# MoE tail: the last item's rows are added on chip by a one-hot matmul instead of a DRAM scatter, with an earlier reload of the accumulator

A Trainium2 kernel in raw Bass, reviewed for correctness before it was run.

## The reference

~~~python
import jax, jax.numpy as jnp
from jax import lax
import numpy as np
D_MODEL = 1024
BATCH = 1
SEQ = 512
DEPTH = 1
CHUNK = 64
MEM_LEN = 256
MIX_DIM = D_MODEL
GLA_HEADS = 4
GLA_DV = MIX_DIM // 2 // GLA_HEADS
GLA_DK = GLA_DV // 2
GLA_GATE_RANK = 16
GLA_TAU = 16.0
SB_HEADS = 8
SB_HD = MIX_DIM // 2 // SB_HEADS
SB_BLOCK = 128
MEM_HEADS = 4
MEM_HD = D_MODEL // MEM_HEADS
N_EXPERTS = 32
TOP_K = 4
D_EXPERT = D_MODEL
SWIGLU_LIMIT = 7.0
SWIGLU_ALPHA = 1.702
EXPERT_BLOCK = 128
EPS = 1e-5
Q_G = GLA_HEADS * GLA_DK
V_G = GLA_HEADS * GLA_DV
SB_W = SB_HEADS * SB_HD
IN_SPLITS = (Q_G, Q_G, V_G, GLA_GATE_RANK, V_G, SB_W, SB_W, SB_W)
IN_DIM = sum(IN_SPLITS)
IN_OFFSETS = tuple(int(v) for v in np.cumsum(IN_SPLITS)[:-1])
kernel_name = "hybrid_gla_stickbreak_moe_block"
def rmsnorm(x, g):
    xf = x.astype(jnp.float32)
    y = xf * lax.rsqrt(jnp.mean(xf * xf, axis=-1, keepdims=True) + EPS)
    return (y * g.astype(jnp.float32)).astype(x.dtype)
def gla_group(q, k, v, log_a):
    B, S, H, dk = q.shape
    dv = v.shape[-1]
    nc = S // CHUNK
    qc = q.reshape(B, nc, CHUNK, H, dk)
    kc = k.astype(jnp.float32).reshape(B, nc, CHUNK, H, dk)
    vc = v.astype(jnp.float32).reshape(B, nc, CHUNK, H, dv)
    G = jnp.cumsum(log_a.astype(jnp.float32).reshape(B, nc, CHUNK, H, dk), axis=2)
    G_end = G[:, :, -1]
    k_dec = kc * jnp.exp(G_end[:, :, None] - G)
    U = jnp.einsum('bnshd,bnshv->bnhdv', k_dec, vc)
    decay = jnp.exp(G_end)
    def step(state, inp):
        d, u = inp
        state = d[..., None] * state + u
        return state, state
    init = jnp.zeros((B, H, dk, dv), jnp.float32)
    _, states = lax.scan(step, init, (jnp.moveaxis(decay, 1, 0), jnp.moveaxis(U, 1, 0)))
    states = jnp.moveaxis(states, 0, 1)
    o = jnp.einsum('bnthd,bnhdv->bnthv', qc.astype(jnp.float32), states)
    return o.reshape(B, S, H, dv).astype(q.dtype)
def stick_breaking_group(q, k, v):
    B, S, H, d = q.shape
    scale = d ** -0.5
    outs = []
    for i in range(S // SB_BLOCK):
        t0 = i * SB_BLOCK
        L = t0 + SB_BLOCK
        qb = q[:, t0:L]
        kb = k[:, :L]
        vb = v[:, :L].astype(jnp.float32)
        z = jnp.einsum('bthd,bshd->bhts', qb, kb).astype(jnp.float32) * scale
        t_pos = t0 + jnp.arange(SB_BLOCK)
        s_pos = jnp.arange(L)
        mask = s_pos[None, :] < t_pos[:, None]
        log_1mb = jnp.where(mask, jax.nn.log_sigmoid(-z), 0.0)
        suffix = lax.cumsum(log_1mb, axis=3, reverse=True) - log_1mb
        A = jnp.where(mask, jnp.exp(jax.nn.log_sigmoid(z) + suffix), 0.0)
        outs.append(jnp.einsum('bhts,bshd->bthd', A, vb))
    return jnp.concatenate(outs, axis=1).astype(q.dtype)
def memory_cross_attention(hq, m, w_mq, w_mk, w_mv, w_mo):
    B, S, _ = hq.shape
    M = m.shape[1]
    q = (hq @ w_mq).reshape(B, S, MEM_HEADS, MEM_HD)
    k = (m @ w_mk).reshape(B, M, MEM_HEADS, MEM_HD)
    v = (m @ w_mv).reshape(B, M, MEM_HEADS, MEM_HD)
    s = jnp.einsum('bthd,bmhd->bhtm', q, k).astype(jnp.float32) * (MEM_HD ** -0.5)
    p = jax.nn.softmax(s, axis=-1).astype(v.dtype)
    o = jnp.einsum('bhtm,bmhd->bthd', p, v).reshape(B, S, MEM_HEADS * MEM_HD)
    return o @ w_mo
def moe_ffn(h, w_router, b_router, w_gu, b_gu, w_down, b_down):
    B, S, D = h.shape
    N = B * S
    hf = h.reshape(N, D)
    logits = (hf @ w_router + b_router).astype(jnp.float32)
    top_vals, top_idx = lax.top_k(logits, TOP_K)
    gates = jax.nn.softmax(top_vals, axis=-1).astype(h.dtype)
    NK = N * TOP_K
    flat_e = top_idx.reshape(NK).astype(jnp.int32)
    flat_w = gates.reshape(NK)
    flat_tok = jnp.repeat(jnp.arange(N, dtype=jnp.int32), TOP_K)
    order = jnp.argsort(flat_e)
    sorted_e = flat_e[order]
    counts = jnp.bincount(flat_e, length=N_EXPERTS).astype(jnp.int32)
    padded = ((counts + EXPERT_BLOCK - 1) // EXPERT_BLOCK) * EXPERT_BLOCK
    pad_end = jnp.cumsum(padded)
    pad_start = pad_end - padded
    start = jnp.cumsum(counts) - counts
    rank = jnp.arange(NK, dtype=jnp.int32) - start[sorted_e]
    dest = pad_start[sorted_e] + rank
    n_blocks = -(-(NK + N_EXPERTS * (EXPERT_BLOCK - 1)) // EXPERT_BLOCK)
    M = n_blocks * EXPERT_BLOCK
    slot_tok = jnp.full((M,), N, jnp.int32).at[dest].set(flat_tok[order])
    slot_w = jnp.zeros((M,), h.dtype).at[dest].set(flat_w[order])
    block_start = jnp.arange(n_blocks, dtype=jnp.int32) * EXPERT_BLOCK
    block_expert = jnp.minimum(jnp.sum(block_start[:, None] >= pad_end[None, :], axis=1), N_EXPERTS - 1).astype(jnp.int32)
    h_pad = jnp.concatenate([hf, jnp.zeros((1, D), hf.dtype)], axis=0)
    xs = h_pad[slot_tok].reshape(n_blocks, EXPERT_BLOCK, D)
    def expert_block(args):
        xb, e = args
        gu = xb @ w_gu[e] + b_gu[e]
        gate, lin = gu[:, :D_EXPERT], gu[:, D_EXPERT:]
        gate = jnp.minimum(gate, SWIGLU_LIMIT)
        lin = jnp.clip(lin, -SWIGLU_LIMIT, SWIGLU_LIMIT)
        act = (lin + 1.0) * (gate * jax.nn.sigmoid(SWIGLU_ALPHA * gate))
        return act @ w_down[e] + b_down[e]
    ys = lax.map(expert_block, (xs, block_expert)).reshape(M, D) * slot_w[:, None]
    out = jax.ops.segment_sum(ys, slot_tok, num_segments=N + 1)[:N]
    return out.reshape(B, S, D)
def setup_inputs(seed: int = 0) -> dict:
    key = jax.random.key(seed)
    ks = jax.random.split(key, 24)
    def nrm(k, shape, scale):
        return jax.random.normal(k, shape, jnp.float32) * scale
    def gain(k, shape):
        return 1.0 + 0.05 * jax.random.normal(k, shape, jnp.float32)
    L = DEPTH
    return {
        'x': nrm(ks[0], (BATCH, SEQ, D_MODEL), 1.0),
        'mem': nrm(ks[1], (BATCH, MEM_LEN, D_MODEL), 1.0),
        'g_mix': gain(ks[2], (L, D_MODEL)),
        'w_in': nrm(ks[3], (L, D_MODEL, IN_DIM), D_MODEL ** -0.5),
        'w_gla_gate': nrm(ks[4], (L, GLA_GATE_RANK, Q_G), GLA_GATE_RANK ** -0.5),
        'b_gla_gate': nrm(ks[5], (L, Q_G), 0.5),
        'g_gla_head': gain(ks[6], (L, GLA_DV)),
        'w_out': nrm(ks[7], (L, MIX_DIM, D_MODEL), MIX_DIM ** -0.5),
        'g_mem_q': gain(ks[8], (L, D_MODEL)),
        'g_mem_kv': gain(ks[9], (L, D_MODEL)),
        'w_mq': nrm(ks[10], (L, D_MODEL, MEM_HEADS * MEM_HD), D_MODEL ** -0.5),
        'w_mk': nrm(ks[11], (L, D_MODEL, MEM_HEADS * MEM_HD), D_MODEL ** -0.5),
        'w_mv': nrm(ks[12], (L, D_MODEL, MEM_HEADS * MEM_HD), D_MODEL ** -0.5),
        'w_mo': nrm(ks[13], (L, MEM_HEADS * MEM_HD, D_MODEL), (MEM_HEADS * MEM_HD) ** -0.5),
        'g_ffn': gain(ks[14], (L, D_MODEL)),
        'w_router': nrm(ks[15], (L, D_MODEL, N_EXPERTS), D_MODEL ** -0.5),
        'b_router': nrm(ks[16], (L, N_EXPERTS), 0.01),
        'w_gu': nrm(ks[17], (L, N_EXPERTS, D_MODEL, 2 * D_EXPERT), D_MODEL ** -0.5),
        'b_gu': nrm(ks[18], (L, N_EXPERTS, 2 * D_EXPERT), 0.02),
        'w_down': nrm(ks[19], (L, N_EXPERTS, D_EXPERT, D_MODEL), D_EXPERT ** -0.5),
        'b_down': nrm(ks[20], (L, N_EXPERTS, D_MODEL), 0.02),
        'g_final': gain(ks[21], (D_MODEL,)),
    }
def reference(x, mem, g_mix, w_in, w_gla_gate, b_gla_gate, g_gla_head, w_out,
              g_mem_q, g_mem_kv, w_mq, w_mk, w_mv, w_mo,
              g_ffn, w_router, b_router, w_gu, b_gu, w_down, b_down, g_final):
    B, S, _ = x.shape
    for l in range(DEPTH):
        h = rmsnorm(x, g_mix[l])
        proj = h @ w_in[l]
        qg, kg, vg, glr, rg, qs, ks_, vs = jnp.split(proj, IN_OFFSETS, axis=-1)
        log_a = jax.nn.log_sigmoid((glr @ w_gla_gate[l] + b_gla_gate[l]).astype(jnp.float32)) / GLA_TAU
        o_gla = gla_group(qg.reshape(B, S, GLA_HEADS, GLA_DK) * (GLA_DK ** -0.5),
                          kg.reshape(B, S, GLA_HEADS, GLA_DK),
                          vg.reshape(B, S, GLA_HEADS, GLA_DV),
                          log_a.reshape(B, S, GLA_HEADS, GLA_DK))
        o_gla = rmsnorm(o_gla, g_gla_head[l]).reshape(B, S, V_G) * jax.nn.silu(rg)
        o_sb = stick_breaking_group(qs.reshape(B, S, SB_HEADS, SB_HD),
                                    ks_.reshape(B, S, SB_HEADS, SB_HD),
                                    vs.reshape(B, S, SB_HEADS, SB_HD)).reshape(B, S, SB_W)
        x = x + jnp.concatenate([o_gla, o_sb], axis=-1) @ w_out[l]
        x = x + memory_cross_attention(rmsnorm(x, g_mem_q[l]), rmsnorm(mem, g_mem_kv[l]),
                                       w_mq[l], w_mk[l], w_mv[l], w_mo[l])
        x = x + moe_ffn(rmsnorm(x, g_ffn[l]), w_router[l], b_router[l],
                        w_gu[l], b_gu[l], w_down[l], b_down[l])
    return rmsnorm(x, g_final)
_drawn_inputs = setup_inputs
def setup_inputs(seed=0):
    import zlib
    import numpy as np
    out = dict(_drawn_inputs(seed))
    spreads = {}
    factors = {'b_gu': 5.846, 'b_down': 6.682}
    for name, (base, spread) in spreads.items():
        noise = np.random.default_rng([zlib.crc32(name.encode()), seed]).standard_normal(out[name].shape)
        drawn = base * np.exp(spread * noise) if base else spread * noise
        out[name] = __import__('jax').numpy.asarray(drawn.astype(out[name].dtype))
    for name, factor in factors.items():
        out[name] = (out[name] * factor).astype(out[name].dtype)
    return out
~~~

## The kernel before

This version passed the check below.

Parts that the change does not touch are left out, as marked.

~~~python
from contextlib import ExitStack
import numpy as np
import concourse.bass as bass
from concourse import mybir
F32 = mybir.dt.float32
F32R = mybir.dt.float32r
I32 = mybir.dt.int32
U32 = mybir.dt.uint32
ALU = mybir.AluOpType
ACT = mybir.ActivationFunctionType
AX = mybir.AxisListType
P = 128
T = 512
TT = T // P
D = 1024
KT = D // P
M = 256
MT_ = M // P
EPS = 1e-5
GLA_CHUNK = 64
N_CHUNKS = T // GLA_CHUNK
TAU = 16.0
SB_HEADS = 8
MEM_HEADS = 4
E = 32
K = 4
C = 96
OVER = T // C
MAX_ITEMS = E + T * K // C
COLS = MAX_ITEMS + 1
PADS = C
LIMIT = 7.0
ALPHA = 1.702
QG, KG, VG, GLR, RG, QS, KS, VS = 0, 256, 512, 1024, 1040, 1552, 2064, 2576
# ... lines 35 to 50 left out
FILL = [
# ... lines 52 to 60 left out
DVE_FILL = {"kg", "gz", "U", "gT"}
# ... lines 62 to 117 left out
SB_SEG = [(0, 0, 0), (1, 0, 512), (2, 0, 896), (2, 256, 1152)]
SB_COLS = 1280
def build(nc, x, mem, g_mix, w_in, w_gla_gate, b_gla_gate, g_gla_head, w_out, g_mem_q, g_mem_kv,
          w_mq, w_mk, w_mv, w_mo, g_ffn, w_router, b_router, w_gu, b_gu, w_down, b_down, g_final, out):
    plan = plan_banks()
    rows_dram = nc.dram_tensor("rows_scratch", [T, D], F32).ap()
    acc_dram = nc.dram_tensor("acc_scratch", [T + PADS, D], F32).ap()
    with ExitStack() as ctx:
        def sb(name, shape, dt=F32):
            return ctx.enter_context(nc.sbuf_tensor(name, shape, dt))
        def sem(name):
            return ctx.enter_context(nc.semaphore(name))
# ... lines 130 to 133 left out
        X = sb("X", [P, TT, D])
        A = sb("A", [P, 4096])
        h_at = nc.sbuf_base
        H = sb("H", [P, KT, T])
        mix_at = nc.sbuf_base
        MIX = sb("MIX", [P, KT, T])
# ... lines 140 to 182 left out
        qg = QGb[:, :].rearrange("p (j t) -> p j t", j=2)
        state = STb[:, :].rearrange("p (c j d) -> p c j d", c=N_CHUNKS, j=2)
        gla_junk = MIX[:, 0, 0:P]
        mem_rows = VSb[:, :].rearrange("p (i d) -> p i d", i=MT_)
        mem_junk = STb[:, 0:D]
        kmT = RGb[:, :].rearrange("p (k m) -> p k m", k=KT)
        vm = STb[:, :].rearrange("p (i d) -> p i d", i=MT_)
        qmT = A[:, :].rearrange("p (j t) -> p j t", j=8)
        probs = scratch[:, 0:4096].rearrange("p (i h m) -> p i h m", i=TT, h=MEM_HEADS)
# ... lines 192 to 195 left out
        b_rt = QGb[0:E, 288:289]
        logitsT = STb[0:E, 0:T]
        logits = QGb[:, 320:448].rearrange("p (i e) -> p i e", i=TT)
        top_v = QGb[:, 448:480].rearrange("p (i k) -> p i k", i=TT)
# ... lines 200 to 228 left out
        oh_item = VGb[:, 1536:2048].rearrange("p (n e) -> p n e", n=16)
        earlier_e = RGb[:, 0:1024].rearrange("p (a b) -> p a b", a=E)
        over_m = RGb[:, 1024:2048].rearrange("p (a b) -> p a b", a=E)
        slot_gate = KDb[0:C, 0:COLS]
        acc_f = KDb[0:C, COLS:2 * COLS]
        acc_row = KDb[0:C, 108:108 + COLS].bitcast(I32)
        src_row = KDb[0:C, 164:164 + COLS].bitcast(I32)
        item_expert = KDb[:, 220:220 + 64].bitcast(I32)
        n_items_i = KDb[:, 284:285].bitcast(I32)
        last_item_i = KDb[:, 285:286].bitcast(I32)
        late_item_i = KDb[:, 289:290].bitcast(I32)
        gather_idx = KDb[0:C, 286:287].bitcast(I32)
        scatter_idx = KDb[0:C, 287:288].bitcast(I32)
        gate_cur = KDb[0:C, 288:289]
        gate_last = KDb[0:C, 290:291]
        bias_cur = KDb[:, 296:312]
        src_f = KDb[0:C, 320:320 + COLS]
        iota_c = KDb[:, 400:400 + C]
        x_rows = H[0:C, 0:2, :].rearrange("p a b -> p (a b)")
        y_rows = H[0:C, 2:4, :].rearrange("p a b -> p (a b)")
        g_fin = H[:, 4:6, :].rearrange("p a b -> p (a b)")
        fl = MIX[:, :, :].rearrange("p a b -> p (a b)")
        pick_rhs = fl[:, 0:32 * COLS].rearrange("p (n two m) -> p n two m", n=16, two=2)
        in_item = fl[:, 32 * COLS:48 * COLS].rearrange("p (n m) -> p n m", n=16)
        in_slot = STb[:, 512:512 + 16 * C].rearrange("p (n c) -> p n c", n=16)
        gate_h = fl[:, 0:384].rearrange("p (k c) -> p k c", k=4)
        sig_h = fl[:, 384:768].rearrange("p (k c) -> p k c", k=4)
        lin_h = fl[:, 768:1536].rearrange("p (k c) -> p k c", k=KT)
        xs_next = fl[:, 1536:2304].rearrange("p (k c) -> p k c", k=KT)
        xsT = fl[:, 2304:3072].rearrange("p (k c) -> p k c", k=KT)
        lin_rows = H[0:C, 6:8, :].rearrange("p a b -> p (a b)")
        ring_r = nc.alloc_sbuf_tensor_at("ring_split", [P, 6, 4096], F32R, offset=ring_at)
        H_hi = nc.alloc_sbuf_tensor_at("H_hi", [P, KT, T], F32R, offset=h_at)
        H_lo = nc.alloc_sbuf_tensor_at("H_lo", [P, KT, T], F32R, offset=x_at)
        w_glr_lo = nc.alloc_sbuf_tensor_at("w_glr_lo", [P, KT, 16], F32R, offset=glr_at)
        MIX_lo = nc.alloc_sbuf_tensor_at("MIX_lo", [P, KT, T], F32R, offset=mix_at)
        mT_hi = nc.alloc_sbuf_tensor_at("mT_hi", [P, KT, M], F32R, offset=vg_at)
        mT_lo = nc.alloc_sbuf_tensor_at("mT_lo", [P, KT, M], F32R, offset=q_at)
        w_hi = [nc.alloc_sbuf_tensor_at("w_hi_a", [P, 2, 2, D], F32R, offset=x_at + 4096 * 4),
                nc.alloc_sbuf_tensor_at("w_hi_x", [P, 2, 2, D], F32R, offset=x_at)]
        act_hi = nc.alloc_sbuf_tensor_at("act_hi", [P, KT, C], F32R, offset=v_at)
        act_lo = nc.alloc_sbuf_tensor_at("act_lo", [P, KT, C], F32R, offset=v_at + 768 * 4)
        xs_hi = nc.alloc_sbuf_tensor_at("xs_hi", [P, KT, C], F32R, offset=v_at + 1536 * 4)
        xs_lo = nc.alloc_sbuf_tensor_at("xs_lo", [P, KT, C], F32R, offset=v_at + 2304 * 4)
        psum = ctx.enter_context(nc.psum_tensor("psum", [P, 8, 512], F32))
        def bank(name):
            return psum[:, plan.bank[name], :]
        s_const = sem("constants_built")
        s_x = [sem(f"x_tile_loaded_{i}") for i in range(TT)]
        s_gain = sem("gain_rows_loaded")
        s_ghead = sem("gla_gain_loaded")
# ... lines 280 to 337 left out
        s_g0 = sem("gate_first_half_filled")
        s_gmin = sem("gate_half_clamped")
        s_sig = sem("gate_half_sigmoid_ready")
        s_linrow = sem("lin_rows_ready")
        s_lt = sem("lin_rows_transposed")
        s_ltt = sem("lin_transposes_taken")
        s_actf = sem("act_half_ready")
        s_acthi = sem("act_half_hi_ready")
        s_actlo = sem("act_half_lo_ready")
        s_xnext = sem("next_xT_ready")
        s_xhi = sem("xT_hi_ready")
        s_xlo = sem("xT_lo_ready")
        s_xs = sem("xT_in_place")
        s_gcur = sem("item_gate_column_ready")
        s_yrow = sem("item_y_rows_ready")
        s_sidx = sem("scatter_index_ready")
        s_scat = sem("item_rows_added")
        s_yfree = sem("item_y_rows_scattered")
        s_mstep = sem("item_dve_step")
        s_fss = sem("final_square_sum_ready")
        s_fout = sem("final_rows_ready")
        s_out = sem("output_stored")
        class Chain:
            def __init__(self, engine, semaphore):
                self.engine, self.sem, self.n = engine, semaphore, 0
            def inc(self, ins):
                self.n += 1
                ins.then_inc(self.sem, 1)
            def wait(self):
                self.engine.wait_ge(self.sem, self.n)
            def link(self, ins):
                self.inc(ins)
                self.wait()
        def wait_filled(eng, name):
            eng.wait_ge(s_full, plan.filled(name))
# ... lines 373 to 378 left out
        LOADS = [
            (0, cols(w_in, QS), None), (1, cols(w_in, KS), None), (2, cols(w_in, VS), None),
            (0, cols(w_in, QG), ("qs", 3)), (2, cols(w_in, VG), ("vs", 3)), (0, cols(w_in, RG), ("kg", 3)),
            (2, cols(w_out, 0), ("vg", 3)), (0, cols(w_out, 512), ("rg", 3)),
# ... lines 383 to 387 left out
        X_AGAIN = 8
        LOADED = [sum(s == l[0] for l in LOADS) for s in range(6)]
        SLOT_FREED = {0: ("y2", 3, 1), 1: ("y2", 3, 1), 2: ("y2", 3, 0), 3: ("y2", 3, 0),
                      4: ("oc", 3, 1), 5: ("oc", 3, 1)}
        SPLITS = {
            "q": (0, 1, 4, None), "k": (1, 1, 5, None), "v": (2, 1, 3, None),
            "qg": (0, 2, 1, ("ks", 3)), "vg": (2, 2, 3, ("vs", 3)), "rg": (0, 3, 1, ("kg", 3)),
            "out0": (2, 3, 3, ("vg", 3)), "out1": (0, 4, 1, ("rg", 3)),
# ... lines 396 to 400 left out
        SPLIT_ORDER = list(SPLITS)
# ... lines 402 to 405 left out
        HI_ORDER = ([("hT", k) for k in range(KT)] + [("glr",), ("mix", 4), ("mix", 5), ("mix", 6)]
# ... lines 407 to 433 left out
        def _(sp):
            for i in range(TT):
                sp.dma_start(X[:, i, :], x[0, i * P:(i + 1) * P, :]).then_inc(s_x[i], 16)
            for n, (s, src, after) in enumerate(LOADS):
                if n == X_AGAIN:
                    for i in range(TT):
                        wait_filled(sp, ("rg", 3))
                        sp.dma_start(X[:, i, :], x[0, i * P:(i + 1) * P, :]).then_inc(s_x[i], 16)
                if after is not None:
                    wait_filled(sp, after)
                sp.dma_start(slot(s), src).then_inc(s_w[s], 16)
# ... lines 445 to 471 left out
            with sp.Fori(2, n) as t:
                e = sp.value_load(item_expert[0:1, bass.ds(t, 1)], min_val=0, max_val=E - 1)
                d = sp.value_load(item_expert[0:1, bass.ds(t - 1, 1)], min_val=0, max_val=E - 1)
                for c in range(4):
                    sp.wait_ge(s_lused, 4 * t + c - 3)
                    load_lin(e, c)
                for c in range(4):
                    sp.wait_ge(s_items, 1)
                    sp.wait_ge(s_gused, 4 * t - 3 + c)
                    load_gate(e, c)
                    sp.wait_ge(s_dused, 4 * t - 3 + c)
                    load_down(d, c)
            d = sp.value_load(item_expert[0:1, bass.ds(m, 1)], min_val=0, max_val=E - 1)
            for c in range(4):
                sp.wait_ge(s_lused, 4 * m + c + 1)
                sp.dma_start(lin_w(c), down_rows(d, c)).then_inc(s_m[8 + c], 16)
            sp.wait_ge(s_scat, 16 * n)
            for i in range(TT):
                sp.dma_start(X[:, i, :], acc_dram[i * P:(i + 1) * P, :]).then_inc(s_x[i], 16)
            for i in range(TT):
                sp.wait_ge(s_fout, i + 1)
                sp.dma_start(out[0, i * P:(i + 1) * P, :], xn[:, i, :]).then_inc(s_out, 16)
            sp.wait_ge(s_out, 16 * TT)
        @block.tensor
        def _(pe):
            mm = nc.tensor.matmul
            def begin(name):
                b = plan.before[name]
                if b is not None:
                    wait_emptied(pe, b)
                return bank(name)
            def done(last):
                last.then_inc(s_full, 1)
            def contract_split(dst, lhs, rhs, order=range(KT), before_k=lambda n, k: None, last=True):
                for n, k in enumerate(order):
                    before_k(n, k)
                    for j, (a, b) in enumerate(((0, 0), (0, 1), (1, 0))):
                        ins = mm(dst, lhsT=lhs(a, k), rhs=rhs(b, k), start=n == 0 and j == 0,
                                 stop=n == KT - 1 and j == 2)
                return ins
# ... lines 512 to 679 left out
            pe.wait_ge(s_sba, SB_HEADS)
            def project_out(stage, i, half, name, order=tuple(range(KT)), before_k=lambda n, k: None):
                wait_split(name)
                b = begin((stage, i, half))
# ... lines 684 to 691 left out
            MIX_ORDER = (4, 5, 6, 0, 1, 2, 3, 7)
# ... lines 693 to 754 left out
            for h in range(MEM_HEADS):
                for mt in range(MT_):
                    wait_emptied(pe, ("pT", h, mt))
                for dt in range(2):
                    b = begin(("oc", h, dt))
                    for mt in range(MT_):
                        o = h * 256 + dt * P
                        last = mm(b, lhsT=vm[:, mt, o:o + P], rhs=probsT[:, h, mt, :],
                                  start=mt == 0, stop=mt == 1)
                    done(last)
            for i in range(TT):
                for half in range(2):
                    project_out("y2", i, half, ("mo0", "mo1")[half],
                                before_k=lambda n, f: wait_emptied(pe, ("oc", f // 2, f % 2)))
            transpose_rows("h3T", xn, 2 * TT, True)
            pe.wait_ge(s_route_w, 32)
            b = begin(("logitsT",))
            for k in range(KT):
                wait_emptied(pe, ("h3T", k))
                last = mm(b[0:E, :], lhsT=w_rt[:, k, :], rhs=H[:, k, :], start=k == 0, stop=k == KT - 1)
            done(last)
            wait_emptied(pe, ("logitsT",))
# ... lines 777 to 783 left out
            for i2 in range(TT):
                mm(b[:, i2 * E:(i2 + 1) * E], lhsT=before[:, :], rhs=picks[:, i2, :], start=i2 == 0,
                   stop=True, skip_group_check=True)
                last = mm(b[:, (i2 + 1) * E:(TT + 1) * E], lhsT=ones[:, :],
                          rhs=picks[:, i2, :].unsqueeze(1).broadcast_to([P, TT - i2, E]),
                          start=i2 == 0, stop=True, skip_group_check=True)
            done(last)
            pe.wait_ge(s_gatee, 1)
# ... lines 792 to 795 left out
            for i in range(TT):
                for half in range(2):
                    if (i, half) == (TT - 1, 1):
                        b = begin(("table",))
                        for n in range(TT * K):
                            if n % K == 0:
                                pe.wait_ge(s_onehot, n // K + 1)
                            last = mm(b[0:C, 0:2 * COLS], lhsT=in_slot[:, n, :],
                                      rhs=pick_rhs[:, n, :, :].rearrange("p two m -> p (two m)"),
                                      start=n == 0, stop=n == TT * K - 1)
                        done(last)
                    b = begin(("bd", i, half))
                    done(mm(b, lhsT=gate_eT[i * E:(i + 1) * E, :],
                            rhs=bdown[i * E:(i + 1) * E, half * 512:(half + 1) * 512],
                            start=True, stop=True))
            wait_emptied(pe, ("bd", 3, 1))
            G0, G1, L0, T0, Y0 = 0, 1, 2, 4, 6
            TERMS = ((0, 0), (0, 1), (1, 0))
            def item_transpose(t, to=T0):
                pe.wait_ge(s_xrow, 16 * t + 16)
                for k in range(KT):
                    last = nc.tensor.transpose(psum[:, to + k // 4, (k % 4) * C:(k % 4 + 1) * C],
                                               x_rows[:, k * P:(k + 1) * P], ident[0:C, 0:C])
                last.then_inc(s_xt, 1)
            def lin_transpose(t):
                pe.wait_ge(s_linrow, t + 1)
                pe.wait_ge(s_xnext, t + 1)
                for f in range(KT):
                    last = nc.tensor.transpose(psum[:, T0 + f // 4, (f % 4) * C:(f % 4 + 1) * C],
                                               lin_rows[:, f * P:(f + 1) * P], ident[0:C, 0:C])
                last.then_inc(s_lt, 1)
            def gate_block(dst, k, f, q):
                return mm(psum[:, dst, q * C:(q + 1) * C], lhsT=gate_w(k // 2)[:, k % 2, f * P:(f + 1) * P],
                          rhs=xsT[:, k, :], start=k == 0 and q == 0, stop=k == KT - 1,
                          skip_group_check=True)
            def lin_and_gate(t):
                pe.wait_ge(s_xlo, t + 1)
                if not isinstance(t, int) or t > 0:
                    pe.wait_ge(s_linrow, t)
                    pe.wait_ge(s_gmin, 2 * t - 1)
                for c in range(4):
                    pe.wait_ge(s_llo, 4 * t + c + 1)
                    for pos in range(12):
                        k2, n, half = pos // 6, pos // 2 % 3, pos % 2
                        k = 2 * c + k2
                        a, b = TERMS[n]
                        rows_ = (xs_lo if a else xs_hi)[:, k, :]
                        cols_ = (lin_lo(c) if b else chunk_hi(c))[:, k2, half * 512:half * 512 + 512]
                        x_last = mm(psum[0:C, L0 + half, :], lhsT=rows_, rhs=cols_, start=k == 0 and n == 0,
                                    stop=k == KT - 1 and n == 2, skip_group_check=True)
                        if pos == 0:
                            if c == 0:
# ... lines 848 to 855 left out
            def down_chunk(v, c, gate, lo=down_lo, to=Y0):
# ... lines 857 to 859 left out
                for pos in range(12):
                    k2, n, half = pos // 6, pos // 2 % 3, pos % 2
                    f = 2 * c + k2
                    a, b = TERMS[n]
                    rows_ = (act_lo if a else act_hi)[:, f, :]
                    cols_ = (lo(c) if b else chunk_hi(c))[:, k2, half * 512:half * 512 + 512]
                    x_last = mm(psum[0:C, to + half, :], lhsT=rows_, rhs=cols_, start=f == 0 and n == 0,
                                stop=f == KT - 1 and n == 2, skip_group_check=True)
                    if gate and pos < 8:
                        w_last = gate_block(G1, 2 * c + pos // 4, 4 + pos % 4, pos % 4)
                        if pos == 7:
                            w_last.then_inc(s_gused, 1)
                x_last.then_inc(s_dused, 1)
            def down_and_gate(t, transpose_next=True):
                pe.wait_ge(s_gmin, 2 * t)
                for c in range(4):
                    down_chunk(t, c, True)
                    if c == 0:
                        lin_transpose(t)
# ... lines 879 to 883 left out
            pe.sem_inc(s_dused, 4)
            item_transpose(0)
            lin_and_gate(0)
            for c in range(4):
                for q in range(8):
                    last = gate_block(G1, 2 * c + q // 4, 4 + q % 4, q % 4)
                last.then_inc(s_gused, 1)
            lin_transpose(0)
            lin_and_gate(1)
            with pe.Fori(1, m) as t:
                down_and_gate(t)
                lin_and_gate(t + 1)
            down_and_gate(m, transpose_next=False)
            for c in range(4):
                down_chunk(m + 1, c, False, lin_lo, L0)
        @block.scalar
        def _(act):
            ch = Chain(act, s_act)
            go = nc.scalar.activation
            nc.scalar.preload_act_table_set("natural_log_exp_and_others")
            for n, g in enumerate((g_mix, g_mem_q, g_mem_kv, g_ffn)):
                act.dma_start(gain_rows[n * KT:(n + 1) * KT, :],
                              g[0, :].rearrange("(k p) -> k p", p=P)).then_inc(s_gain, 16)
            def took(name, ins):
                assert plan.taker[name] == "act"
                ch_took[0] += 1
                assert plan.emptied(name) == ch_took[0], name
                ins.then_inc(s_act_took, 1)
            ch_took = [0]
            def power_half(dst, src, n):
                ch.link(go(dst, src, ACT.Ln, bias=eps_col[:, :], scale=1.0 / n))
                return go(dst, dst, ACT.Exp, scale=-0.5)
            def norm_rows(base, col):
                for i in range(TT):
                    base(i)
                    ch.link(go(xn[:, i, :], X[:, i, :], ACT.Square, accum_out=ssq[:, col + i:col + i + 1]))
                    ch.link(power_half(rstd[:, col + i:col + i + 1], ssq[:, col + i:col + i + 1], D))
# ... lines 921 to 923 left out
            for i in range(TT):
                act.wait_ge(s_x[i], 16)
                ch.link(go(xn[:, i, :], X[:, i, :], ACT.Square, accum_out=ssq[:, i:i + 1]))
                power_half(rstd[:, i:i + 1], ssq[:, i:i + 1], D).then_inc(s_r0, 1)
# ... lines 928 to 936 left out
            def split_hi(name, u):
                s, nth, _, used = SPLITS[name]
                wait_slot(act, s, nth)
                if used is not None:
                    wait_filled(act, used)
                go(chunk_part(name, 0)[:, 4 * u:4 * u + 4, :], slot(s)[:, 4 * u:4 * u + 4, :],
# ... lines 943 to 969 left out
            def fill(g):
# ... lines 971 to 979 left out
                if kind == "gz":
                    if g[1] == 1:
                        wait_emptied(act, g)
                        ch.link(go(KDb[:, :], log_a.rearrange("p i c -> p (i c)"), ACT.Abs))
                        ch.link(go(KDb[:, :], KDb[:, :], ACT.Exp, scale=-1.0))
                        go(KDb[:, :], KDb[:, :], ACT.Ln, bias=one_col[:, :]).then_inc(s_gzln, 1)
                    return
                wait_filled(act, g)
# ... lines 988 to 1187 left out
            def sigmoid(t, half):
                act.wait_ge(s_gmin, 2 * t + half + 1)
                go(sig_h, gate_h, ACT.Sigmoid, scale=ALPHA).then_inc(s_sig, 1)
            def xT_hi(t):
# ... lines 1192 to 1194 left out
                go(xs_hi[:, :, :], xs_next, ACT.Copy).then_inc(s_xhi, 1)
            def a_hi(t, half):
                act.wait_ge(s_actf, 2 * t + half + 1)
                act.wait_ge(s_dused, 4 * t + 2 * half + 2)
                go(act_hi[:, 4 * half:4 * half + 4, :], gate_h, ACT.Copy).then_inc(s_acthi, 1)
            def y_out(v):
                go(gate_cur, slot_gate[:, bass.ds(v - 1, 1)], ACT.Copy).then_inc(s_gcur, 1)
                act.wait_ge(s_gcur, v)
                act.wait_ge(s_dused, 4 * v + 4)
                act.wait_ge(s_yfree, v)
                go(y_rows.rearrange("p (a b) -> p a b", a=2), psum[0:C, 6:8, :], ACT.Copy,
                   scale=gate_cur).then_inc(s_yrow, 1)
            def y_out_last(v):
                go(gate_last, slot_gate[:, bass.ds(v - 1, 1)], ACT.Copy).then_inc(s_gcur, 1)
                act.wait_ge(s_gcur, v)
                act.wait_ge(s_dused, 4 * v + 4)
                go(lin_rows.rearrange("p (a b) -> p a b", a=2), psum[0:C, 2:4, :], ACT.Copy,
                   scale=gate_last).then_inc(s_yrow, 1)
            act.sem_inc(s_dhi, 4)
            act.sem_inc(s_acthi, 2)
# ... lines 1215 to 1226 left out
            lin_hi(1, 2)
            a_hi(0, 0)
            lin_hi(1, 3)
            sigmoid(0, 1)
            down_hi(1, 0)
            a_hi(0, 1)
            down_hi(1, 1)
            with act.Fori(1, m) as t:
# ... lines 1235 to 1239 left out
                lin_hi(t + 1, 0)
                a_hi(t, 0)
                lin_hi(t + 1, 1)
                lin_hi(t + 1, 2)
                sigmoid(t, 1)
                lin_hi(t + 1, 3)
                y_out(t)
                down_hi(t + 1, 0)
                a_hi(t, 1)
                down_hi(t + 1, 1)
            lin_out(m)
            down_hi(m, 2)
            sigmoid(m, 0)
            down_hi(m, 3)
            down_hi(m + 1, 0, last=True)
            a_hi(m, 0)
            down_hi(m + 1, 1, last=True)
            down_hi(m + 1, 2, last=True)
            sigmoid(m, 1)
            down_hi(m + 1, 3, last=True)
            a_hi(m, 1)
            y_out(m)
            y_out_last(m + 1)
            nc.scalar.preload_act_table_set("natural_log_exp_and_others")
            for i in range(TT):
                act.wait_ge(s_x[i], 48)
                ch.link(go(xn[:, i, :], X[:, i, :], ACT.Square, accum_out=ssq[:, i:i + 1]))
                power_half(rstd[:, i:i + 1], ssq[:, i:i + 1], D).then_inc(s_fss, 1)
        @block.vector
        def _(dve):
            ch = Chain(dve, s_dve)
            v = nc.vector
            n_took = [0]
            def took(name, ins):
                assert plan.taker[name] == "dve"
                n_took[0] += 1
                assert plan.emptied(name) == n_took[0], name
                ins.then_inc(s_dve_took, 1)
            def copy_out(name, dst, scale=None):
                wait_filled(dve, name)
                if scale is None:
                    took(name, v.tensor_copy(dst, bank(name)))
                else:
                    took(name, v.tensor_scalar(dst, bank(name), scale, None, ALU.mult))
            for i in range(TT):
                dve.wait_ge(s_r0, i + 1)
                v.tensor_scalar(xn[:, i, :], X[:, i, :], rstd[:, i:i + 1], None, ALU.mult)\
                    .then_inc(s_xn, 1)
                if i == 2:
# ... lines 1289 to 1324 left out
            def sb_softplus(h):
                dve.wait_ge(s_sbln, h + 1)
                b0 = 3 * (h % 2)
                w, s_ = sb_w[h % 2], sb_sp[h % 2]
                ch.inc(v.scalar_tensor_tensor(s_[:, 0:512], psum[:, b0, :], 0.0, w[:, 0:512],
                                              ALU.max, ALU.add))
                v.scalar_tensor_tensor(s_[:, 512:SB_COLS].rearrange("p (a b) -> p a b", a=2),
# ... lines 1332 to 1444 left out
            def add_residual(stage, i, half):
                wait_filled(dve, (stage, i, half))
                dve.wait_ge(s_x[i], 32)
                o = half * 512
                took((stage, i, half), v.tensor_tensor(X[:, i, o:o + 512], X[:, i, o:o + 512],
# ... lines 1450 to 1493 left out
            for i in range(TT):
                for hp in range(2):
                    wait_filled(dve, ("sc", i, hp))
                    c = 4 * i + 2 * hp
                    v.reduce_max(neg_max[:, c:c + 2],
                                 bank(("sc", i, hp)).rearrange("p (a b) -> p a b", a=2), AX.X,
                                 negate=True).then_inc(s_smax, 1)
                if i > 0:
                    normalize(i - 1)
# ... lines 1503 to 1620 left out
            STEPS = 12
# ... lines 1622 to 1665 left out
            def bias(st, t):
                if not isinstance(t, int):
                    dve.wait_ge(s_gmin, 2 * t)
                e = t if isinstance(t, int) else dve.value_load(item_expert[0:1, bass.ds(t, 1)], min_val=0,
                                                                max_val=E - 1)
                st.link(v.tensor_copy(bias_cur, bguT[:, :, bass.ds(e, 1)].rearrange("p f o -> p (f o)")))
            def gate_in(st, t, half):
# ... lines 1673 to 1677 left out
                st.link(v.tensor_tensor(gate_h, psum[:, half, 0:4 * C].rearrange("p (k c) -> p k c", k=4),
                                        over_c(bias_cur[:, 4 * half:4 * half + 4]), ALU.add))
                v.tensor_scalar_min(gate_h, gate_h, LIMIT).then_inc(s_gmin, 1)
            def lin_in(st, t):
                dve.wait_ge(s_lt, t + 1)
# ... lines 1683 to 1751 left out
            st = Steps(m)
            bias(st, m)
            gate_in(st, m, 0)
            down_lo_part(m, 2)
            lin_in(st, m)
            activate(st, m, 0)
            down_lo_part(m, 3)
            last_down_lo_part(m + 1, 0)
            a_lo(m, 0)
            last_down_lo_part(m + 1, 1)
            last_down_lo_part(m + 1, 2)
            gate_in(st, m, 1)
            activate(st, m, 1)
            a_lo(m, 1)
            last_down_lo_part(m + 1, 3)
            dve.wait_ge(s_gfin, 16)
            for i in range(TT):
                dve.wait_ge(s_fss, i + 1)
                v.scalar_tensor_tensor(xn[:, i, :], X[:, i, :], rstd[:, i:i + 1], g_fin, ALU.mult,
                                       ALU.mult).then_inc(s_fout, 1)
        @block.gpsimd
        def _(pool):
            ch = Chain(pool, s_pool)
            g = nc.gpsimd
            ch.link(g.memset(eps_col[:, :], EPS))
            pool.sem_inc(s_eps, 1)
            for tile, value in ((ident, 1.0), (neg_tri, -1.0), (chunk_after, 1.0 / TAU), (before, 1.0)):
                ch.inc(g.memset(tile[:, :], value))
            ch.inc(g.memset(neg_ones[:, :], -1.0))
            ch.inc(g.memset(ones[:, :], 1.0))
            ch.inc(g.memset(one_col[:, :], 1.0))
            ch.inc(g.memset(glrT, 1.0))
            ch.inc(g.memset(chunk_of[:, :], 0.0))
            ch.wait()
            def keep(tile, cmp, cm, step, base=0):
                ch.inc(g.affine_select(out=tile, in_=tile, compare_op=cmp, fill=0.0, base=base,
                                       pattern=[[step, P]], channel_multiplier=cm))
            keep(ident[:, :], ALU.is_equal, 1, -1)
            keep(neg_tri[:, :], ALU.is_ge, 1, -1)
            keep(chunk_after[:, :], ALU.is_gt, 1, -1)
# ... lines 1792 to 1797 left out
            def mask(buf):
                for i in range(TT):
                    o = SB_SEG[i][2]
                    ins = g.affine_select(out=buf[:, o:o + P], in_=buf[:, o:o + P], compare_op=ALU.is_gt,
                                          fill=0.0, base=0, pattern=[[1, P]], channel_multiplier=-1)
                    if i < TT - 1:
                        ch.inc(ins)
# ... lines 1805 to 1815 left out
            wait_filled(pool, ("y2", 0, 0))
            imp = dict(allow_small_or_imprecise_dtypes=True)
            ch.inc(g.iota(iota_e, pattern=[[1, E]], base=0, channel_multiplier=0, **imp))
            ch.inc(g.iota(iota_o, pattern=[[1, 32]], base=0, channel_multiplier=0, **imp))
            ch.inc(g.iota(iota_c, pattern=[[1, C]], base=0, channel_multiplier=0, **imp))
            ch.inc(g.iota(tok_less, pattern=[[P, TT]], base=-T, channel_multiplier=1, **imp))
            ch.inc(g.iota(pad_row, pattern=[[0, 1]], base=T, channel_multiplier=1, **imp))
            ch.link(g.memset(earlier_e, 1.0))
            ch.link(g.affine_select(out=earlier_e, in_=earlier_e, compare_op=ALU.is_gt, fill=0.0, base=0,
                                    pattern=[[1, E], [-1, E]], channel_multiplier=0))
            pool.sem_inc(s_const, 1)
            def first_gather(t):
                if t > 0:
                    pool.wait_ge(s_xt, t)
                g.indirect_dma_start(out=x_rows, out_offset=None, in_=rows_dram[:, :],
                                     in_offset=bass.IndirectOffsetOnAxis(src_row[:, t:t + 1], 0))\
                    .then_inc(s_xrow, 16)
            def gather(t):
                pool.wait_ge(s_xt, t)
                g.tensor_copy(gather_idx, src_row[:, bass.ds(t, 1)]).then_inc(s_gidx, 1)
                pool.wait_ge(s_rowsout, 16 * TT)
                pool.wait_ge(s_gidx, t)
                g.indirect_dma_start(out=x_rows, out_offset=None, in_=rows_dram[:, :],
                                     in_offset=bass.IndirectOffsetOnAxis(gather_idx, 0))\
                    .then_inc(s_xrow, 16)
            pool.wait_ge(s_rowsout, 16 * TT)
            pool.wait_ge(s_items, 1)
            first_gather(0)
            n = pool.value_load(n_items_i[0:1, 0:1], min_val=E, max_val=MAX_ITEMS)
            def scatter(w, rows_=y_rows):
                if not isinstance(w, int):
                    pool.wait_ge(s_scat, 16 * w - 16)
                    pool.sem_inc(s_yfree, 1)
                g.tensor_copy(scatter_idx, acc_row[:, bass.ds(w - 1, 1)]).then_inc(s_sidx, 1)
                pool.wait_ge(s_accinit, 16 * TT)
                pool.wait_ge(s_sidx, w)
                pool.wait_ge(s_yrow, w)
                g.indirect_dma_start(out=acc_dram[:, :],
                                     out_offset=bass.IndirectOffsetOnAxis(scatter_idx, 0),
                                     in_=rows_, in_offset=None, compute_op=ALU.add).then_inc(s_scat, 16)
            pool.sem_inc(s_yfree, 1)
            pool.sem_inc(s_gidx, 3)
            for t in range(1, 4):
                first_gather(t)
            scatter(1)
            with pool.Fori(4, n) as t:
                gather(t)
                scatter(t - 2)
            late = pool.value_load(late_item_i[0:1, 0:1], min_val=E - 3, max_val=MAX_ITEMS - 3)
            scatter(late + 1)
            scatter(late + 2)
            scatter(late + 3, lin_rows)
            pool.wait_ge(s_scat, 16 * n)
_INS = ["x", "mem", "g_mix", "w_in", "w_gla_gate", "b_gla_gate", "g_gla_head", "w_out", "g_mem_q",
        "g_mem_kv", "w_mq", "w_mk", "w_mv", "w_mo", "g_ffn", "w_router", "b_router", "w_gu", "b_gu",
        "w_down", "b_down", "g_final"]
def kernel(**inputs):
    import concourse.bacc as bacc
    from concourse.bass_utils import run_bass_kernel_spmd
    nc = bacc.Bacc("TRN2", target_bir_lowering=False, num_devices=1)
    arrays, args = {}, []
    for name in _INS:
        a = np.ascontiguousarray(inputs[name])
        arrays[f"in_{name}"] = a
        args.append(nc.dram_tensor(f"in_{name}", a.shape, mybir.dt.from_np(a.dtype), kind="ExternalInput").ap())
    args.append(nc.dram_tensor("out", (1, T, D), F32, kind="ExternalOutput").ap())
    build(nc, *args)
    r = run_bass_kernel_spmd(nc, [arrays], core_ids=[0])
    return r.results[0]["out"]
~~~

## The change

The last routed item no longer goes through the accumulating scatter into `acc_dram` before the final norm. Its gated output rows stay in `lin_rows`. A one-hot matrix built from `acc_f` and a token iota spreads them over the 512 tokens in PSUM, and the vector engine adds the result to `X`. SP can therefore reload `X` from `acc_dram` once the first `n - 1` items have landed, so the reload overlaps the last item's down projection. `y_out(m)` moves earlier on the scalar engine so that the last remaining scatter starts sooner.

~~~diff
--- before.py
+++ after.py
@@ -240,8 +240,9 @@
         gather_idx = KDb[0:C, 286:287].bitcast(I32)
         scatter_idx = KDb[0:C, 287:288].bitcast(I32)
         gate_cur = KDb[0:C, 288:289]
         gate_last = KDb[0:C, 290:291]
+        last_row = KDb[0:C, 291:292]
         bias_cur = KDb[:, 296:312]
         src_f = KDb[0:C, 320:320 + COLS]
         iota_c = KDb[:, 400:400 + C]
         x_rows = H[0:C, 0:2, :].rearrange("p a b -> p (a b)")
@@ -256,8 +257,10 @@
         lin_h = fl[:, 768:1536].rearrange("p (k c) -> p k c", k=KT)
         xs_next = fl[:, 1536:2304].rearrange("p (k c) -> p k c", k=KT)
         xsT = fl[:, 2304:3072].rearrange("p (k c) -> p k c", k=KT)
         lin_rows = H[0:C, 6:8, :].rearrange("p a b -> p (a b)")
+        iota_tok = STb[0:C, 0:T]
+        last_oh = STb[0:C, T:2 * T]
         ring_r = nc.alloc_sbuf_tensor_at("ring_split", [P, 6, 4096], F32R, offset=ring_at)
         H_hi = nc.alloc_sbuf_tensor_at("H_hi", [P, KT, T], F32R, offset=h_at)
         H_lo = nc.alloc_sbuf_tensor_at("H_lo", [P, KT, T], F32R, offset=x_at)
         w_glr_lo = nc.alloc_sbuf_tensor_at("w_glr_lo", [P, KT, 16], F32R, offset=glr_at)
@@ -353,8 +356,12 @@
         s_sidx = sem("scatter_index_ready")
         s_scat = sem("item_rows_added")
         s_yfree = sem("item_y_rows_scattered")
         s_mstep = sem("item_dve_step")
+        s_toki = sem("token_numbers_built")
+        s_lasth = sem("last_item_onehot_ready")
+        s_lastp = sem("last_item_rows_spread")
+        s_xfin = sem("last_item_rows_added")
         s_fss = sem("final_square_sum_ready")
         s_fout = sem("final_rows_ready")
         s_out = sem("output_stored")
         class Chain:
@@ -484,9 +491,9 @@
             d = sp.value_load(item_expert[0:1, bass.ds(m, 1)], min_val=0, max_val=E - 1)
             for c in range(4):
                 sp.wait_ge(s_lused, 4 * m + c + 1)
                 sp.dma_start(lin_w(c), down_rows(d, c)).then_inc(s_m[8 + c], 16)
-            sp.wait_ge(s_scat, 16 * n)
+            sp.wait_ge(s_scat, 16 * m)
             for i in range(TT):
                 sp.dma_start(X[:, i, :], acc_dram[i * P:(i + 1) * P, :]).then_inc(s_x[i], 16)
             for i in range(TT):
                 sp.wait_ge(s_fout, i + 1)
@@ -809,8 +816,9 @@
                             rhs=bdown[i * E:(i + 1) * E, half * 512:(half + 1) * 512],
                             start=True, stop=True))
             wait_emptied(pe, ("bd", 3, 1))
             G0, G1, L0, T0, Y0 = 0, 1, 2, 4, 6
+            LAST_BANKS = (4, 0, 6, 2)
             TERMS = ((0, 0), (0, 1), (1, 0))
             def item_transpose(t, to=T0):
                 pe.wait_ge(s_xrow, 16 * t + 16)
                 for k in range(KT):
@@ -895,8 +903,16 @@
                 lin_and_gate(t + 1)
             down_and_gate(m, transpose_next=False)
             for c in range(4):
                 down_chunk(m + 1, c, False, lin_lo, L0)
+            pe.wait_ge(s_lasth, 1)
+            pe.wait_ge(s_gmin, 2 * m + 2)
+            pe.wait_ge(s_yrow, m + 1)
+            for i in range(TT):
+                for half in range(2):
+                    last = mm(psum[:, LAST_BANKS[i] + half, :], lhsT=last_oh[:, i * P:(i + 1) * P],
+                              rhs=lin_rows[:, half * 512:half * 512 + 512], start=True, stop=True)
+                last.then_inc(s_lastp, 1)
         @block.scalar
         def _(act):
             ch = Chain(act, s_act)
             go = nc.scalar.activation
@@ -1255,15 +1271,15 @@
             a_hi(m, 0)
             down_hi(m + 1, 1, last=True)
             down_hi(m + 1, 2, last=True)
             sigmoid(m, 1)
+            y_out(m)
+            a_hi(m, 1)
             down_hi(m + 1, 3, last=True)
-            a_hi(m, 1)
-            y_out(m)
             y_out_last(m + 1)
             nc.scalar.preload_act_table_set("natural_log_exp_and_others")
             for i in range(TT):
-                act.wait_ge(s_x[i], 48)
+                act.wait_ge(s_xfin, i + 1)
                 ch.link(go(xn[:, i, :], X[:, i, :], ACT.Square, accum_out=ssq[:, i:i + 1]))
                 power_half(rstd[:, i:i + 1], ssq[:, i:i + 1], D).then_inc(s_fss, 1)
         @block.vector
         def _(dve):
@@ -1763,8 +1779,17 @@
             gate_in(st, m, 1)
             activate(st, m, 1)
             a_lo(m, 1)
             last_down_lo_part(m + 1, 3)
+            ch.link(v.tensor_copy(last_row, acc_f[:, bass.ds(m, 1)]))
+            dve.wait_ge(s_toki, 1)
+            v.tensor_scalar(last_oh, iota_tok, last_row, None, ALU.is_equal).then_inc(s_lasth, 1)
+            for i in range(TT):
+                dve.wait_ge(s_lastp, i + 1)
+                dve.wait_ge(s_x[i], 48)
+                v.tensor_tensor(X[:, i, :].rearrange("p (a b) -> p a b", a=2),
+                                X[:, i, :].rearrange("p (a b) -> p a b", a=2),
+                                psum[:, (4, 0, 6, 2)[i]:(4, 0, 6, 2)[i] + 2, :], ALU.add).then_inc(s_xfin, 1)
             dve.wait_ge(s_gfin, 16)
             for i in range(TT):
                 dve.wait_ge(s_fss, i + 1)
                 v.scalar_tensor_tensor(xn[:, i, :], X[:, i, :], rstd[:, i:i + 1], g_fin, ALU.mult,
@@ -1841,9 +1866,9 @@
             pool.wait_ge(s_rowsout, 16 * TT)
             pool.wait_ge(s_items, 1)
             first_gather(0)
             n = pool.value_load(n_items_i[0:1, 0:1], min_val=E, max_val=MAX_ITEMS)
-            def scatter(w, rows_=y_rows):
+            def scatter(w):
                 if not isinstance(w, int):
                     pool.wait_ge(s_scat, 16 * w - 16)
                     pool.sem_inc(s_yfree, 1)
                 g.tensor_copy(scatter_idx, acc_row[:, bass.ds(w - 1, 1)]).then_inc(s_sidx, 1)
@@ -1851,22 +1876,22 @@
                 pool.wait_ge(s_sidx, w)
                 pool.wait_ge(s_yrow, w)
                 g.indirect_dma_start(out=acc_dram[:, :],
                                      out_offset=bass.IndirectOffsetOnAxis(scatter_idx, 0),
-                                     in_=rows_, in_offset=None, compute_op=ALU.add).then_inc(s_scat, 16)
+                                     in_=y_rows, in_offset=None, compute_op=ALU.add).then_inc(s_scat, 16)
             pool.sem_inc(s_yfree, 1)
             pool.sem_inc(s_gidx, 3)
             for t in range(1, 4):
                 first_gather(t)
+            g.iota(iota_tok, pattern=[[1, T]], base=0, channel_multiplier=0, **imp).then_inc(s_toki, 1)
             scatter(1)
             with pool.Fori(4, n) as t:
                 gather(t)
                 scatter(t - 2)
             late = pool.value_load(late_item_i[0:1, 0:1], min_val=E - 3, max_val=MAX_ITEMS - 3)
             scatter(late + 1)
             scatter(late + 2)
-            scatter(late + 3, lin_rows)
-            pool.wait_ge(s_scat, 16 * n)
+            pool.wait_ge(s_scat, 16 * late + 32)
 _INS = ["x", "mem", "g_mix", "w_in", "w_gla_gate", "b_gla_gate", "g_gla_head", "w_out", "g_mem_q",
         "g_mem_kv", "w_mq", "w_mk", "w_mv", "w_mo", "g_ffn", "w_router", "b_router", "w_gu", "b_gu",
         "w_down", "b_down", "g_final"]
 def kernel(**inputs):
~~~

## The check

The check is the build for the chip, then a run in the instruction-level simulator with its race detector on. The run must end, and the outputs must be finite and agree with the reference within bounds. The ways it can end:

A. it passes
B. a data race: two accesses to the same memory (SBUF, PSUM or DRAM) that nothing orders, a PSUM bank conflict among them
C. a semaphore race: a wait that different increments can meet, or an increment or clear that is not ordered with a wait and can change what the wait sees
D. deadlock or hang: instructions wait on each other for ever, whether the build finds the cycle, the simulator stops, or the run times out
E. NaN or inf turns up in an output or on the way
F. wrong values: finite, but they differ from the reference by more than the check allows
G. a read of memory that was never written or still holds another tile's data, or an access out of bounds
H. the build refuses the kernel: no space, an operand or instruction that the hardware rules do not allow, or a check of the builder such as low-precision accumulation
I. the chip stops the program with an error

## The review, before the run

**Counts.** `m` is `n - 1`. Scatters now run for w = 1, then 2..n-3 from `Fori(4, n)`, then `late + 1` and `late + 2`, with `late = n - 3`. That totals `n - 1` scatters, or 16·m on `s_scat`. It matches both `sp.wait_ge(s_scat, 16 * m)` and the pool's `16 * late + 32`. `s_yrow` still reaches m+1, `s_lastp` and `s_xfin` reach 4, and `s_x[i]` reaches 48. `s_yfree` reaches m, which is all `y_out(m)` needs.

**Deadlock from the ACT reorder.** `y_out(m)` waits for `s_dused >= 4m+4`, which is the end of `down_chunk(m, 3)`. That work needs activations and down weights of the previous item, all issued earlier on ACT. `a_hi(m, 1)` and `down_hi(m + 1, 3)` are not needed for it. The loop body also has `y_out` ahead of `a_hi(t, 1)`. Safe.

**PSUM reuse.** The spread uses banks 4-5, 0-1, 6-7 and 2-3.
- Banks 0-1 were last read by `gate_in`, covered by `s_gmin >= 2m+2`.
- Banks 6-7 and 2-3 were last read by `y_out(m)` and `y_out_last`, covered by `s_yrow >= m+1`.
- Banks 4-5 were last read by `lin_in(m)`, before the DVE step that raises `s_lasth`.
- Each product is [128, 512] fp32, one bank, with `start` and `stop` set.

**One-hot operands.** COLS is 54, so `acc_f` is columns 54..107 of `KDb` and stays clear of `bias_cur`. Column 291 is free among the visible views. Pad slots should hold rows at or above T and match no token. `ch.link` orders `last_row` before its use, and `s_toki` orders the iota. `lin_rows` is ordered by `s_yrow`. `STb` carried `logitsT` and `in_slot` earlier; both are finished by `s_items`. Whether a 3072-column view at `v_at` reaches `STb` is in the omitted lines, so that remains a small doubt.

**X itself: least trust.** During the item loop `X` does not hold residual rows. It holds split weights: `w_hi_x` is allocated at `offset=x_at`, and `w_hi_a` at `x_at + 4096 * 4`, which is `A`. Each is `[P, 2, 2, D]`, two chunks of two k-rows. The four chunks that `chunk_hi(c)` selects for c = 0..3 therefore need both tensors, and two of them lie in `X`. Both lin and down matmuls read `chunk_hi(c)`, and the last item is no exception. `down_chunk(m + 1, c, False, lin_lo, L0)` replaces only the lo operand and the output bank.

The old `sp.wait_ge(s_scat, 16 * n)` protected this memory. The nth scatter needed `s_yrow >= n`, which came from `y_out_last`, which waits for `s_dused >= 4(m+1)+4`. Every read of `w_hi_x` was therefore done before SP wrote `X`.

The new wait reaches back only through `y_out(m)`, to `s_dused >= 4m+4`. That proves item m's four down chunks are done and says nothing about item m+1's. After it SP issues `sp.dma_start(X[:, i, :], acc_dram[...])`, with no wait on `s_dused` for the last item. Meanwhile PE still has `down_chunk(m + 1, 0..3)` to read, including the two chunks in `X`.

ACT makes it worse. In the new order `down_hi(m + 1, 3, last=True)` comes after `y_out(m)`, so a scalar write of `chunk_hi(3)` is also unordered with the reload if that chunk is in `X`, as the list order `[w_hi_a, w_hi_x]` suggests.

The added waits do not help. `s_x[i] >= 48` and `s_lastp` order the DVE addition after both the reload and the spread. They do not hold back the DMA. A wait by SP for `s_dused >= 4m+8` before writing `X` would close it.

If the race went undetected, accumulator values would replace weights, or late weight halves would replace accumulator rows, giving wrong finite output.

**Build rules.** The DVE addition has one PSUM input, and shapes match at [P, 2, 512]. `is_equal` against a [C, 1] fp32 scalar is ordinary. No rule is visibly broken.

Chances: A 0.06, B 0.83, C 0.01, D 0.02, E 0.01, F 0.04, G 0.01, H 0.02, I 0.00.

Forecast: B

## The result

The version failed with a data race.

~~~text
RaceCondition: Single-core race (core 0)
WRITE(X) without proper synchronization with prior op READ(w_hi_x_57) which is PE instruction #7619, but this WRITE is only synchronized with PE instructions through #7590. The current op is SDMA packets on HWDGE queue of SP (qSPDynamicHW) engines 0,1,2,3,4,5,6,7,8,9,10,11,12,13,14,15 (#412 on engine 0).
Prior Instruction I-3562 :  PE Matmult out=[dt.float32@psum_set+1024:[[4096, 96], [1, 512]]] in=[dt.float32r@w_hi_x_57_set:[[4096, 128], [1, 512]], dt.float32r@act_lo_59_set+384:[[768, 128], [1, 96]]] start_tensor_calc=False stop_tensor_calc=False tile_size=(128, 128) tile_position=(0, 0) 
Current Instruction I-346 :  SP DMACopy wait:S[item_rows_added]>=R[SP_tmp_343] out=[dt.float32@X_set:[[4096, 128], [1, 1024]]] in=[dt.float32@acc_scratch_set:[[1024, 128], [1, 1024]]] queue=qSPDynamicHW mode=Copy oob_is_err=True cce_op=AluOpType.bypass single_packet=False ant_dge_precooked=True  update:S[x_tile_loaded_0]+=16
~~~

## The repair

A later version passed the same check. Against the failing version:

~~~diff
--- before.py
+++ after.py
@@ -251,18 +251,19 @@
         fl = MIX[:, :, :].rearrange("p a b -> p (a b)")
         pick_rhs = fl[:, 0:32 * COLS].rearrange("p (n two m) -> p n two m", n=16, two=2)
         in_item = fl[:, 32 * COLS:48 * COLS].rearrange("p (n m) -> p n m", n=16)
         in_slot = STb[:, 512:512 + 16 * C].rearrange("p (n c) -> p n c", n=16)
         gate_h = fl[:, 0:384].rearrange("p (k c) -> p k c", k=4)
         sig_h = fl[:, 384:768].rearrange("p (k c) -> p k c", k=4)
         lin_h = fl[:, 768:1536].rearrange("p (k c) -> p k c", k=KT)
         xs_next = fl[:, 1536:2304].rearrange("p (k c) -> p k c", k=KT)
         xsT = fl[:, 2304:3072].rearrange("p (k c) -> p k c", k=KT)
+        x_fin = ring[:, 2, :].rearrange("p (i d) -> p i d", i=TT)
         lin_rows = H[0:C, 6:8, :].rearrange("p a b -> p (a b)")
         iota_tok = STb[0:C, 0:T]
         last_oh = STb[0:C, T:2 * T]
         ring_r = nc.alloc_sbuf_tensor_at("ring_split", [P, 6, 4096], F32R, offset=ring_at)
         H_hi = nc.alloc_sbuf_tensor_at("H_hi", [P, KT, T], F32R, offset=h_at)
         H_lo = nc.alloc_sbuf_tensor_at("H_lo", [P, KT, T], F32R, offset=x_at)
         w_glr_lo = nc.alloc_sbuf_tensor_at("w_glr_lo", [P, KT, 16], F32R, offset=glr_at)
         MIX_lo = nc.alloc_sbuf_tensor_at("MIX_lo", [P, KT, T], F32R, offset=mix_at)
         mT_hi = nc.alloc_sbuf_tensor_at("mT_hi", [P, KT, M], F32R, offset=vg_at)
@@ -486,21 +487,22 @@
                     sp.wait_ge(s_items, 1)
                     sp.wait_ge(s_gused, 4 * t - 3 + c)
                     load_gate(e, c)
                     sp.wait_ge(s_dused, 4 * t - 3 + c)
                     load_down(d, c)
             d = sp.value_load(item_expert[0:1, bass.ds(m, 1)], min_val=0, max_val=E - 1)
             for c in range(4):
                 sp.wait_ge(s_lused, 4 * m + c + 1)
                 sp.dma_start(lin_w(c), down_rows(d, c)).then_inc(s_m[8 + c], 16)
+            sp.wait_ge(s_gused, 4 * m + 4)
             sp.wait_ge(s_scat, 16 * m)
             for i in range(TT):
-                sp.dma_start(X[:, i, :], acc_dram[i * P:(i + 1) * P, :]).then_inc(s_x[i], 16)
+                sp.dma_start(x_fin[:, i, :], acc_dram[i * P:(i + 1) * P, :]).then_inc(s_x[i], 16)
             for i in range(TT):
                 sp.wait_ge(s_fout, i + 1)
                 sp.dma_start(out[0, i * P:(i + 1) * P, :], xn[:, i, :]).then_inc(s_out, 16)
             sp.wait_ge(s_out, 16 * TT)
         @block.tensor
         def _(pe):
             mm = nc.tensor.matmul
             def begin(name):
                 b = plan.before[name]
@@ -1273,19 +1275,19 @@
             down_hi(m + 1, 2, last=True)
             sigmoid(m, 1)
             y_out(m)
             a_hi(m, 1)
             down_hi(m + 1, 3, last=True)
             y_out_last(m + 1)
             nc.scalar.preload_act_table_set("natural_log_exp_and_others")
             for i in range(TT):
                 act.wait_ge(s_xfin, i + 1)
-                ch.link(go(xn[:, i, :], X[:, i, :], ACT.Square, accum_out=ssq[:, i:i + 1]))
+                ch.link(go(xn[:, i, :], x_fin[:, i, :], ACT.Square, accum_out=ssq[:, i:i + 1]))
                 power_half(rstd[:, i:i + 1], ssq[:, i:i + 1], D).then_inc(s_fss, 1)
         @block.vector
         def _(dve):
             ch = Chain(dve, s_dve)
             v = nc.vector
             n_took = [0]
             def took(name, ins):
                 assert plan.taker[name] == "dve"
                 n_took[0] += 1
@@ -1780,25 +1782,25 @@
             activate(st, m, 1)
             a_lo(m, 1)
             last_down_lo_part(m + 1, 3)
             ch.link(v.tensor_copy(last_row, acc_f[:, bass.ds(m, 1)]))
             dve.wait_ge(s_toki, 1)
             v.tensor_scalar(last_oh, iota_tok, last_row, None, ALU.is_equal).then_inc(s_lasth, 1)
             for i in range(TT):
                 dve.wait_ge(s_lastp, i + 1)
                 dve.wait_ge(s_x[i], 48)
-                v.tensor_tensor(X[:, i, :].rearrange("p (a b) -> p a b", a=2),
-                                X[:, i, :].rearrange("p (a b) -> p a b", a=2),
+                v.tensor_tensor(x_fin[:, i, :].rearrange("p (a b) -> p a b", a=2),
+                                x_fin[:, i, :].rearrange("p (a b) -> p a b", a=2),
                                 psum[:, (4, 0, 6, 2)[i]:(4, 0, 6, 2)[i] + 2, :], ALU.add).then_inc(s_xfin, 1)
             dve.wait_ge(s_gfin, 16)
             for i in range(TT):
                 dve.wait_ge(s_fss, i + 1)
-                v.scalar_tensor_tensor(xn[:, i, :], X[:, i, :], rstd[:, i:i + 1], g_fin, ALU.mult,
+                v.scalar_tensor_tensor(xn[:, i, :], x_fin[:, i, :], rstd[:, i:i + 1], g_fin, ALU.mult,
                                        ALU.mult).then_inc(s_fout, 1)
         @block.gpsimd
         def _(pool):
             ch = Chain(pool, s_pool)
             g = nc.gpsimd
             ch.link(g.memset(eps_col[:, :], EPS))
             pool.sem_inc(s_eps, 1)
             for tile, value in ((ident, 1.0), (neg_tri, -1.0), (chunk_after, 1.0 / TAU), (before, 1.0)):
                 ch.inc(g.memset(tile[:, :], value))
~~~

## Which parts matter

Each of these was run through the same check:

- only the part of the repair at lines 260 to 260 (from `lin_rows = H[0:C, 6:8, :].rearrange("p a b -> p (a b)")`) of the failing version: failed with a data race, as before
- the repair without its part at lines 495 to 497 (from `sp.wait_ge(s_scat, 16 * m)`) of the failing version: failed with a data race, as before
- the repair without its part at lines 1282 to 1282 (from `ch.link(go(xn[:, i, :], X[:, i, :], ACT.Square, accum_out=ssq[:, i:i +`) of the failing version: read memory that it had not written, or went out of bounds ("RuntimeError: Attempt to read data for sbuf tensor X (id: 7) accessed memory that's potentially conflicting with /   - w_hi_x_57 (line 272, ")
- the repair without its part at lines 1789 to 1790 (from `v.tensor_tensor(X[:, i, :].rearrange("p (a b) -> p a b", a=2),`) of the failing version: read memory that it had not written, or went out of bounds ("RuntimeError: Attempt to read data for sbuf tensor X (id: 7) accessed memory that's potentially conflicting with /   - w_hi_x_57 (line 272, ")
- the repair without its part at lines 1795 to 1795 (from `v.scalar_tensor_tensor(xn[:, i, :], X[:, i, :], rstd[:, i:i + 1], g_fi`) of the failing version: read memory that it had not written, or went out of bounds ("RuntimeError: Attempt to read data for sbuf tensor X (id: 7) accessed memory that's potentially conflicting with /   - w_hi_x_57 (line 272, ")

## Why

The faulty line is SP's new wait, together with the buffer it guards:

`sp.wait_ge(s_scat, 16 * m)`
`sp.dma_start(X[:, i, :], acc_dram[i * P:(i + 1) * P, :])`

At that point `X` still holds weights. `w_hi_x` is `[P, 2, 2, D]` at `offset=x_at`, which is 4096 words per partition, exactly the size of `X`. `w_hi_a` lies behind it, over `A`.

**What the wait proves.** `s_scat >= 16 * m` needs scatter `m`. That scatter needs `s_yrow >= m`, which comes from `y_out(m)`, which waits for `s_dused >= 4 * m + 4`. PE starts with `pe.sem_inc(s_dused, 4)`, and each `down_and_gate(t)` adds 4. The wait therefore proves the end of `down_chunk(m, 3)`, the last down chunk in `down_and_gate(m)`, and no later PE work. `down_chunk(m + 1, 0..3)` follows on PE and is not covered. Before the change, `16 * n` reached back through `y_out_last` to `s_dused >= 4 * m + 8`, which covers those four chunks.

**The named read.** The matmul writes PSUM at +1024, which is bank 2 = `L0`. It takes `act_lo` at +384 = 4·96, so f = 4, c = 2, k2 = 0. Only `down_chunk(m + 1, c, False, lin_lo, L0)` combines `act_lo` with bank 2. Its term is (1, 0) and its half is 0, so pos = 4. Its weight operand is `w_hi_x` at offset 0, so chunk 2 lies at the start of `X`, under the write to `X[:, 0, :]`. Chunks 0 and 1 have 12 matmuls each, and pos 4 is the fifth of chunk 2: 12 + 12 + 5 = 29. The message gives 7619 − 7590 = 29. If waits take no number, #7590 is the last matmul of `down_chunk(m, 3)`, as the semaphore chain says.

**ACT order.** The swap that puts `y_out(m)` before `down_hi(m + 1, 3, last=True)` is not needed for the reported race, since that race is with a PE read the old order would not have protected either. It exposes ACT's write of chunk 3 as well, but the report names only the one pair. The passing repair keeps the swap.

**The repair.** It moves the reload into `x_fin = ring[:, 2, :]`. The reload no longer writes where `w_hi_x` lives, so the last down projection and the reload can still overlap. That is a cure.
- The view at line 260 alone does nothing: the same race.
- Without the part at lines 495 to 497 the DMA still targets `X`: the same race.
- The ACT and DVE edits move the readers to the new place. Leaving out any one of the three gives a refused read of `X`, whose bytes conflict with `w_hi_x_57`. They are needed for consistency but do not themselves order anything.

**Not settled.** The added `sp.wait_ge(s_gused, 4 * m + 4)` was never removed on its own, because it shares a part with the new destination. By the printed counts its last increment comes at pos 7 of chunk 3 in `down_and_gate(m)`, before the `s_dused` increment that `s_scat` already implies. It thus looks redundant. What ring slot 2 holds is in lines left out; the choice of `s_gused` suggests gate weights.

A smaller change, `sp.wait_ge(s_dused, 4 * m + 8)` before the reload into `X`, should also order the two, at the cost of the overlap. It was not run.

The token one-hot and the PSUM banks of the spread have no part in the reported race. The shortened scatter list is why the wait had to drop to `16 * m`, but its counts are right. The repair leaves all three as they are.

## On a chip

A chip could be harmed too: the code orders nothing between the reload and the last item's down matmuls, so accumulator rows could replace weights that PE has still to read and give finite wrong output. The Trainium skill, on the page "Trainium Architecture — The Big Picture", calls unsynchronised access to the same memory by parallel engines a real hazard. How often the reload would win is shown by nothing here.

## The review in hindsight

The review was right, in letter and in place. The deciding step was to ask what `X` holds at the tail, read `w_hi_x` at `offset=x_at`, and follow the new wait back to its reach: "That proves item m's four down chunks are done and says nothing about item m+1's." It also worked out why `16 * n` had been safe, which shows that the changed count removed a guard beyond the scatter itself.

Its inference that half of the chunks lie in `X`, with `w_hi_a` first, is borne out by the message: chunk 2 reads `w_hi_x` at offset 0. Its separate concern about ACT's late `down_hi(m + 1, 3, last=True)` is sound but is not the pair reported.

The doubt it left open about `STb` is answered in practice: the repair keeps those views and passes. Its proposed cure, a wait for `s_dused >= 4m+8`, differs from the repair and was not run.

## What to carry to other kernels

When a wait is lowered so that a load can start sooner, trace the old value back to everything it used to imply, on every engine, and compare that with what the new value implies. The old wait may have been the only guard of a buffer unrelated to the semaphore's name. For the load's destination, list every tensor whose bytes overlap it and look for any read or write of them that the new wait does not cover, on every engine. If the overlap is wanted, look for a destination whose last reads and writes the new wait already covers, check that in the same way, and move every later reader and writer of the loaded data to it.
